# A change to a kernel

A Trainium2 kernel in Tile. Each change is traced through the code before it is run; then its result is given, and at the end why.

## The inputs

From the reference program:

~~~python
D_MODEL = 2048
BATCH = 1
SEQ = 128
DEPTH = 2
DEC_BATCH = 1
DEC_SEQ = 128
PAST_LEN = 128
GRID_W = 64
A_WIDTH = 1024
A_HEADS = 8
A_DK = A_WIDTH // A_HEADS
A_DV = A_WIDTH // A_HEADS
B_WIDTH = 1024
B_GROUPS = 4
B_CHUNK = 128
C_GROUPS = 4
SCAN_CHUNK = 64
D_FF = 5632
CONV_W = 3
N_HGRN_LAYERS = (DEPTH + 1) // 2
IN_WIDTH_0 = 5 * A_WIDTH + 2 * B_WIDTH
IN_SPLITS = (A_WIDTH, 2 * A_WIDTH, 3 * A_WIDTH, 4 * A_WIDTH, 5 * A_WIDTH, 5 * A_WIDTH + B_WIDTH)
EPS = 1e-6
kernel_name = 'hybrid_hgrn2_gmlp_fnet_convffn_diffusion_step'
_first_inputs = setup_inputs
_narrow_inputs = setup_inputs
~~~

The reference program's inputs, by name, type and shape:

~~~text
x_prompt: float32 [1, 128, 2048]
x_sample: float32 [1, 128, 2048]
state_l0_hgrn: float32 [1, 2, 8, 128, 128]
c: float32 [1, 2048]
c_ctx: float32 [2048]
mod_w_0: float32 [2048, 12288]
mod_b_0: float32 [12288]
norm1_0: float32 [2048]
w_in_0: float32 [2048, 7168]
hgrn_lb: float32 [2, 2, 1024]
hgrn_gnorm_0: float32 [128]
gmlp_vnorm_0: float32 [1024]
gmlp_ws_0: float32 [4, 128, 128]
gmlp_bs_0: float32 [4, 128]
w_out_0: float32 [2048, 2048]
norm2_0: float32 [2048]
ffn_up_0: float32 [2048, 11264]
ffn_conv_w_0: float32 [3, 11264]
ffn_conv_b_0: float32 [11264]
ffn_down_0: float32 [5632, 2048]
mod_w_1: float32 [2048, 12288]
mod_b_1: float32 [12288]
norm1_1: float32 [2048]
w_out_1: float32 [2048, 2048]
norm2_1: float32 [2048]
ffn_up_1: float32 [2048, 11264]
ffn_conv_w_1: float32 [3, 11264]
ffn_conv_b_1: float32 [11264]
ffn_down_1: float32 [5632, 2048]
final_norm: float32 [2048]
~~~

## The kernel

This version passes the check below. Parts that the changes do not touch are left out, as marked.

~~~python
from collections import deque
from contextlib import ExitStack
import numpy as np
import concourse.bass as bass
import concourse.tile as tile
from concourse import mybir
from concourse._compat import with_exitstack
F32 = mybir.dt.float32
F32R = mybir.dt.float32r
U8 = mybir.dt.uint8
AF = mybir.ActivationFunctionType
ALU = mybir.AluOpType
PSUM = bass.MemoryType.PSUM
P = 128
D = 2048
KD = D // P
T = 256
# ... lines 18 to 34 stand in the diff
SLOT_B = (0, 1, 2, 3, 12, 13, 14, 15)
SLOT_A = (4, 5, 6, 7, 8, 9, 10, 11)
class Stream:
    def __init__(self, nc, raw_pool, hl_pool):
        self.nc, self.hl_pool = nc, hl_pool
        self.pools = {"raw": raw_pool}
        self.order = {"raw": [], "early": []}
        self.steps = []
        self.units = []
        self.bg = deque()
        self.tails = deque()
        self.soon = deque()
        self.flags = set()
    def unit(self, ap, steps, pool="raw"):
        u = len(self.units)
        self.units.append([ap, len(steps), None, pool, len(self.order[pool])])
        self.order[pool].append(u)
        for s in steps:
            s["u"] = u
            self.steps.append(s)
    def call(self, fn):
        self.steps.append(dict(kind="call", fn=fn))
    def run(self):
        nc = self.nc
        todo = [s for s in self.steps if s["kind"] == "main"]
        state = dict(split=0, dma=0)
# ... lines 61 to 71 stand in the diff
            loads()
        def split_next():
            s = todo[state["split"]]
            if s["u"] >= state["dma"]:
                return False
            raw = self.units[s["u"]][2]
# ... lines 78 to 89 left out
        done = 0
        loads()
        for s in self.steps:
            if s["kind"] == "call":
                s["fn"]()
            elif s["kind"] == "ahead":
                while state["split"] < done + s["n"] and split_next():
                    pass
            elif s["kind"] == "raw":
                loaded(s)
                s["fn"](self.units[s["u"]][2])
# ... lines 101 to 109 stand in the diff
                while "w" not in s:
                    if not split_next():
                        self.soon.popleft()()
                if s["pre"]:
                    s["pre"]()
                s["fn"](*s.pop("w"))
# ... lines 116 to 131 left out
    def hurry(self):
        while self.soon:
            self.soon.popleft()()
# ... lines 135 to 141 left out
def backbone_kernel(ctx: ExitStack, tc: tile.TileContext, a: dict):
    nc = tc.nc
    const = ctx.enter_context(tc.tile_pool(name="const", bufs=1))
    raw_pool = ctx.enter_context(tc.tile_pool(name="raw", bufs=RAW_BUFS))
    hl_pool = ctx.enter_context(tc.tile_pool(name="hl", bufs=HL_BUFS))
# ... lines 147 to 153 stand in the diff
        return acc_pool.tile([P, 512], F32, tag="acc", name="acc")
    X = const.tile([P, KD, T], F32, name="X")
    H = const.tile([P, KD, 512], F32R, name="H")
    held = {}
    late = {}
# ... lines 159 to 173 stand in the diff
    st = Stream(nc, raw_pool, hl_pool)
    def open_g0():
        held["G0"] = const.tile([P, 16, 512], F32R, tag="g0", name="G0")
    def g0(i):
        return held["G0"][:, i]
# ... lines 179 to 211 stand in the diff
        nc.scalar.activation(out=lbt, in_=lbt, func=AF.Exp)
        nc.vector.tensor_add(out=top, in0=lbt[:, 0], in1=lbt[:, 1])
        nc.vector.reciprocal(out=top, in_=top)
        nc.vector.tensor_mul(out=lb[:, 0], in0=lbt[:, 0], in1=top)
# ... lines 216 to 264 stand in the diff
        if mod_todo:
            _, ap, step = mod_todo.popleft()
            st.unit(ap, [step])
# ... lines 268 to 276 left out
    def add_square(t):
        if t == 0:
            stat["late"] = []
        if t >= 12:
            sq = late["pool"].tile([P, T], F32, tag="sq4", name="sq4", bufs=4)
# ... lines 282 to 284 left out
        sq = tmp.tile([P, T], F32, tag="sq", name="sq")
# ... lines 286 to 315 left out
    def sum_tokens(x, first, last):
        if first:
            stat["ps"] = misc()
        for g in range(2):
            nc.tensor.matmul(
                stat["ps"][:, g : g + 1],
                lhsT=x[:, g * P : (g + 1) * P],
                rhs=ones[:, 0:1],
                start=(first and g == 0),
# ... lines 325 to 335 stand in the diff
            ps = misc()
            across(ps, d)
            nc.scalar.copy(out=rstd, in_=ps[:, 0:T])
        return rows
    def set_amul(gain, sec, k0=0, n=KD):
        nc.vector.scalar_tensor_tensor(
            out=amul[:, :, k0 : k0 + n],
            in0=mods[:, sec, :, k0 : k0 + n],
            scalar=1.0,
            in1=vec(gain + k0, n).unsqueeze(1).to_broadcast([P, 2, n]),
            op0=ALU.add,
            op1=ALU.mult,
        )
    def put_norm(gain, sec=None, ahead=HL_BUFS):
        rows = []
        def sums():
            st.flush()
            if sec is not None:
                set_amul(gain, sec)
            parts = [ssum] + stat["late"]
# ... lines 356 to 366 stand in the diff
        n = src.shape[-1]
        nc.scalar.copy(out=out[:, 0:n], in_=src)
        nc.vector.tensor_tensor(
            out=out[:, n : 2 * n], in0=src, in1=out[:, 0:n].bitcast(F32), op=ALU.subtract
        )
    def make_h(kt, shift):
        h = tmp.tile([P, T], F32, tag="h", name="h")
        (nc.vector if kt < 2 else nc.gpsimd).tensor_tensor(
            out=h, in0=X[:, kt], in1=rstd, op=ALU.mult
        )
        for g in range(2):
            s = slice(g * P, (g + 1) * P)
            nc.vector.tensor_scalar(
                out=h[:, s],
                in0=h[:, s],
                scalar1=amul[:, g, kt : kt + 1],
                scalar2=mods[:, shift, g, kt : kt + 1],
                op0=ALU.mult,
                op1=ALU.add,
            )
        split(H[:, kt], h)
# ... lines 388 to 395 left out
    def t_products(ps, wh, wl, rhs, kts, first, last):
        for j in range(4):
            b, jj = divmod(j, 2)
            c = slice(j * P, (j + 1) * P)
            for i, kt in enumerate(kts):
                for n, (w, xs) in enumerate(((wh, HI), (wh, LO), (wl, HI))):
                    nc.tensor.matmul(
# ... lines 403 to 407 left out
                        skip_group_check=True,
                    )
    def n_products(ps, wh, wl, rhs, kts, first, last):
        for g in range(2):
            hi, lo = slice(g * P, (g + 1) * P), slice(T + g * P, T + (g + 1) * P)
            for i, kt in enumerate(kts):
                for n, (xs, w) in enumerate(((hi, wh), (hi, wl), (lo, wh))):
                    nc.tensor.matmul(
                        ps[g][:, :],
                        lhsT=rhs(kt)[:, xs],
                        rhs=w[:, i, :],
                        start=(kt == first and n == 0),
                        stop=(kt == last and n == 2),
# ... lines 421 to 427 stand in the diff
                    ps.clear()
                    ps.extend(acc() for _ in range(2))
                products(ps, wh, wl, rhs, kts, first, last)
                if kts[1] == last:
                    end(ps)
            steps.append(
                dict(kind="main", half=half, fn=fn, pre=(lambda kts=kts: pre(kts)) if pre else None)
            )
        st.unit(ap, steps)
    def put_group(weight, index, nk, products, rhs, end, pre=None, after=None):
        ps = []
# ... lines 439 to 443 left out
    def hk(kt):
        return H[:, kt]
    def put_mixers():
        cur = {}
        class sp:
            @staticmethod
            def tile(*args, **kw):
                return held["mixers"].tile(*args, **{"bufs": 1, **kw})
        def begin():
# ... lines 453 to 458 stand in the diff
            "p (b w d h t) -> p b w d h t", b=2, w=2, d=2, h=2
        )
        def store(out, ps, spill, func, queue=st.bg, front=False):
            for b in range(2):
                o = out[:, b * 512 : (b + 1) * 512]
                if spill is not None:
                    nc.vector.tensor_tensor(out=o, in0=ps[b], in1=spill[:, b], op=ALU.add)
                else:
                    nc.scalar.activation(out=o, in_=ps[b], func=func or AF.Copy)
            if spill is not None and func is not None:
                todo = (lambda: nc.scalar.activation(out=out, in_=out, func=func), None)
                if front:
                    queue.extendleft(reversed(todo))
                else:
                    queue.extend(todo)
        def end_z(pair):
            def end(ps, spill=None):
# ... lines 476 to 501 left out
            def end(ps, spill=None):
                if block:
                    st.until(("uses", name))
                t = cur[name] = sp.tile([P, 4, T], F32, tag=name, name=name)
                cur[name + " block"] = block
                store(t.rearrange("p j t -> p (j t)"), ps, spill, func, st.bg if name == "q" else st.tails, name == "ga")
            return end
        def end_v(block):
            def end(ps, spill=None):
                if block:
                    st.until(("uses", "v"))
                v = cur["v"] = sp.tile([P, 2, 512], F32, tag="v", name="v")
                store(v.rearrange("p g n -> p (g n)"), ps, spill, None)
                queue_pair(2 * block)
# ... lines 516 to 523 left out
        def queue_head(pair, hh, pt):
# ... lines 525 to 529 left out
            scale = float(P) ** -0.5
# ... lines 531 to 536 left out
            def part(g, d):
                return slice((2 * g + d) * P, (2 * g + d + 1) * P)
            def scan():
                s0 = alloc("s0", [P, 2, P])
                nc.scalar.dma_start(out=s0, in_=a["s0"][h])
                B = alloc("B", [P, 2, T])
                for d in range(2):
# ... lines 544 to 550 stand in the diff
                        op1=ALU.add,
                    )
            def diffs():
                Dt, E = alloc("D", [P, 2, T]), alloc("E", [P, 2, T])
                for d in range(2):
                    b = chunks(t["B"][:, d])
                    ref, end = (31, 32)[d], (63, 0)[d]
# ... lines 558 to 574 left out
            def scaled():
                nc.gpsimd.tensor_tensor(out=t["D"], in0=K, in1=t["D"], op=ALU.mult)
                nc.gpsimd.tensor_tensor(out=t["E"], in0=K, in1=t["E"], op=ALU.mult)
                for d in range(2):
                    nc.vector.scalar_tensor_tensor(
                        out=Z[:, d], in0=q, scalar=scale, in1=Z[:, d], op0=ALU.mult, op1=ALU.mult
                    )
                for d in range(2):
                    nc.vector.scalar_tensor_tensor(
                        out=K[:, d], in0=q, scalar=scale, in1=t["B"][:, d], op0=ALU.mult, op1=ALU.mult
# ... lines 585 to 591 stand in the diff
                        nc.tensor.transpose(kt[:, part(g, d)], t["E"][:, d, s], ident)
                        for ch in range(2):
                            o0 = 64 * ch
                            e, l = (0, 32) if d == 0 else (32, 0)
                            for j0, jn, i0 in ((0, 64, l), (e, 32, e)):
                                j0, i0 = o0 + j0, o0 + i0
                                nc.tensor.matmul(
                                    ps[j0 : j0 + jn, part(g, d).start + i0 : part(g, d).start + i0 + 32],
                                    lhsT=t["D"][:, d, g * P + j0 : g * P + j0 + jn],
                                    rhs=Z[:, d, g * P + i0 : g * P + i0 + 32],
                                    start=True,
# ... lines 603 to 609 stand in the diff
                S1 = alloc("S1", [P, 4, P])
                S2 = alloc("S2", [P, 2, P])
                for g in range(2):
# ... lines 613 to 620 left out
                for d in range(2):
                    end = (63, 0)[d]
                    first, second = 64 * d + end, 64 * (1 - d) + end
# ... lines 624 to 665 left out
                t["sq"] = tmp.tile([P, T], F32, tag="sq", name="osq")
# ... lines 667 to 708 left out
        def end_vb(block):
            def end(ps, spill=None):
# ... lines 711 to 716 left out
                def stats(g):
                    vv = vvs[g]
                    vs = sp.tile([P, 2], F32, tag="vs", name="vs", bufs=2)
                    for i in range(2):
                        sq = tmp.tile([P, T], F32, tag="h", name="vsq")
# ... lines 722 to 729 left out
                def mix(i):
                    m = misc()
                    gi = 2 * block + i
                    for ct in range(2):
                        for g in range(2):
                            c0 = i * T + ct * P
                            o0 = ct * T + g * P
# ... lines 737 to 743 stand in the diff
                    for ct in range(2):
                        j = 2 * i + ct
                        b8 = 4 * block + j
                        y = tmp.tile([P, T], F32, tag="h", name="y")
                        for g in range(2):
                            nc.vector.scalar_tensor_tensor(
# ... lines 750 to 756 stand in the diff
                        nc.gpsimd.tensor_tensor(out=y, in0=y, in1=u4[:, j], op=ALU.mult)
                        split(g0(SLOT_B[b8]), y)
                for f, i in ((stats, 0), (stats, 1), (mix, 0), (mix, 1)):
                    st.tails.extend((lambda f=f, i=i: f(i), None))
                st.flag(("uses", "u"), st.tails)
            return end
# ... lines 763 to 770 left out
        spill = const.tile([P, N_SPILL, 2, 512], F32, tag="g0", name="spill")
        pss = [[] for _ in range(N_SPILL)]
        def to_spill(i, first):
            def end(ps):
                for b in range(2):
                    if first:
                        nc.scalar.copy(out=spill[:, i, b], in_=ps[b])
                    else:
                        nc.vector.tensor_tensor(
# ... lines 780 to 818 stand in the diff
                for j in range(4):
                    t = 4 * cg + j
                    for g in range(2):
                        s = slice(g * P, (g + 1) * P)
                        z = ps[j // 2][:, (j % 2) * T + g * P : (j % 2) * T + (g + 1) * P]
                        nc.vector.scalar_tensor_tensor(
                            out=X[:, t, s],
                            in0=z,
                            scalar=mods[:, sec, g, t : t + 1],
                            in1=X[:, t, s],
                            op0=ALU.mult,
                            op1=ALU.add,
                        )
                    if square:
                        add_square(t)
            put_group(
# ... lines 835 to 839 left out
                end,
                None,
                after if cg == 0 else None,
# ... lines 843 to 857 stand in the diff
                    c[:, P:T].rearrange("p (r t) -> p r t", r=2),
                    z[:, P:T].rearrange("p (r t) -> p r t", r=2),
                    64,
# ... lines 861 to 872 stand in the diff
            return c
        base_up = 0
# ... lines 875 to 881 stand in the diff
                    zs, cv = [], {}
                    for b in range(2):
                        z = late["pool"].tile([P, 2, T], F32, tag="z", name="z", bufs=3)
                        nc.scalar.copy(out=z.rearrange("p j t -> p (j t)"), in_=ps[b])
                        zs += [z[:, 0], z[:, 1]]
                    def task(j):
                        cv[j] = conv(zs[j], tile0 + 2 * gi + j % 2 + (NFT if j >= 2 else 0))
                    def gate(j):
# ... lines 890 to 896 stand in the diff
                    a["up"][layer],
                    base_up,
                    KD,
# ... lines 900 to 932 stand in the diff
            ab = late["pool"].tile([P, 512], F32, tag="z", name="ab", bufs=3)
            a3 = late["pool"].tile([P, P], F32, tag="a3", name="a3")
            nc.scalar.copy(out=ab[:, 0:256], in_=ps[:, 0:256])
            nc.gpsimd.memset(ab[:, 256:257], 0.0)
            nc.scalar.copy(out=ab[:, 257:512], in_=ps[:, 257:512])
# ... lines 938 to 940 left out
        def stage2(n, ab, a3):
            cg, g = divmod(n, 2)
            y = misc()
            for i, (l, r, sgn) in enumerate(
                (
                    (ab[:, 0:128], ab[:, 256:384], 1),
                    (ab[:, 128:256], ab[:, 384:512], 1),
                    (a3, ab[:, 256:384], 2),
                    (ab[:, 128:256], ab[:, 384:512], 2),
# ... lines 950 to 957 stand in the diff
            nc.vector.tensor_tensor(
                out=held["G0"][:, 4 * cg : 4 * cg + 4, T + g * P : T + (g + 1) * P],
                in0=yv,
                in1=out_h.bitcast(F32),
                op=ALU.subtract,
            )
        def fn():
            st.flush()
            prev = None
            for kt in range(4):
                make_h(kt, 6)
            for n in range(9):
                now = stage1(n) if n < 8 else None
                for kt in range(2 * n + 4, min(KD, 2 * n + 6)):
                    make_h(kt, 6)
                if prev:
                    stage2(n - 1, *prev)
                prev = now
        st.call(fn)
    def finish():
        for kt in range(KD):
            if kt % 3 < 2:
                nc.vector.scalar_tensor_tensor(
                    out=X[:, kt], in0=X[:, kt], scalar=vec(C_FIN + kt), in1=rstd, op0=ALU.mult, op1=ALU.mult
                )
            else:
                nc.scalar.mul(X[:, kt], X[:, kt], vec(C_FIN + kt))
                nc.gpsimd.tensor_tensor(out=X[:, kt], in0=X[:, kt], in1=rstd, op=ALU.mult)
            if kt % 2 == 1:
# ... lines 987 to 1009 stand in the diff
    def reload_x():
        st.flush()
        phase.close()
        open_late()
        nc.scalar.dma_start(out=X, in_=a["x"])
    put_projection(a["w_out"][0], KD, g0, 2, True, after=reload_x)
# ... lines 1016 to 1028 left out
    put_norm(None, ahead=0)
    st.call(finish)
    st.run()
def _host(inputs):
# ... lines 1033 to 1035 left out
    def units(w, order):
        k, n = w.shape[0], len(order)
        w = w[:, order].reshape(k // 512, 4, P, n // 512, 512)
        return np.ascontiguousarray(w.transpose(3, 0, 2, 1, 4)).reshape(-1, P, 2048)
    a = {}
    cst = []
    for l in range(2):
# ... lines 1043 to 1051 stand in the diff
    a["cond"] = np.stack([per_channel(x["c_ctx"]), per_channel(x["c"][0])], 1)
    a["cst"] = np.concatenate(cst, 1)
    assert a["cst"].shape == (P, N_CST)
    a["x"] = np.concatenate(
        [x[n][0].reshape(P, KD, P).transpose(2, 1, 0) for n in ("x_prompt", "x_sample")], 2
    )
    a["s0"] = x["state_l0_hgrn"][0].transpose(1, 2, 0, 3)
    a["wsT"] = x["gmlp_ws_0"].transpose(2, 0, 1)
    a["bs"] = np.broadcast_to(x["gmlp_bs_0"][None], (P, 4, P))
    plain = np.arange(D)
    mod = []
# ... lines 1063 to 1069 stand in the diff
    A = 1024
    order = []
    for b in range(2):
# ... lines 1073 to 1081 left out
    rows = np.empty(D, np.int64)
# ... lines 1083 to 1091 left out
    ups, downs = [], []
    for l in range(2):
        order = []
        for i in range(NFT // 2):
# ... lines 1096 to 1103 stand in the diff
    same = (j // 64) == (i // 64)
    fwd, bwd = same & (j <= i), same & (j >= i)
    a["cmask"] = np.concatenate([fwd, bwd, fwd, bwd], 1).astype(np.float32)
    ang = 2 * np.pi * ((j * i) % P) / P
    a["pos"] = (np.stack([np.cos(ang), -np.sin(ang), np.sin(ang)], 1) / 256).astype(np.float32)
# ... lines 1109 to 1124 left out
    for name, shape in _OUTS.items():
# ... lines 1126 to 1133 left out
~~~

## The check

Each version is built for the chip and then run in the instruction-level simulator with its race detector on. The run must end, and the outputs must be finite and agree with the reference within bounds. A version can fail by a data race, a semaphore race, a deadlock, NaN or inf, wrong values, a read of memory that it has not written, or a refusal by the build. The simulator fills memory that was never written with NaN and refuses most reads of bytes that still belong to an earlier tile. Tile gives a tile its slot at its first write; tiles of one tag take their slots in the order in which the code first writes them, while other ready work may be reordered; a deadlock over slots is found when the kernel is built.

## Change 1, to the kernel above

~~~diff
--- before.py
+++ after.py
@@ -18,17 +18,20 @@
 HEADS = 8
 FF = 5632
 NFT = FF // P
-HALF_TILES = (24, 20)
+CUTS = (16, 16, 12)
 EPS = 1e-6
 N_SPILL = 7
+CHUNKS = (2, 2, 4, 4, 4)
 RAW_BUFS = 4
-HL_BUFS = 3
+EARLY_BUFS = 4
+HL_BUFS = 4
 ACC_BUFS = 4
-MISC_BUFS = 4
+FILL = (2, 2)
+DVE_MODS = set()
+MISC_BUFS = 3
 C_N1, C_N2, C_FIN = (0, 32), (16, 48), 64
 C_MODB = 80
-C_CW = C_MODB + 2 * 96
-C_LB = C_CW + 2 * 88 * 4
+C_LB = C_MODB + 2 * 96
 C_GN = C_LB + 32
 C_VN = C_GN + 1
 N_CST = C_VN + 8
@@ -61,11 +64,11 @@
         def loads():
             while state["dma"] < len(self.units):
                 u = self.units[state["dma"]]
-                before = u[4] - RAW_BUFS
+                before = u[4] - (RAW_BUFS if u[3] == "raw" else EARLY_BUFS)
                 if before >= 0 and self.units[self.order[u[3]][before]][1]:
                     break
                 u[2] = self.pools[u[3]].tile([P, 2048], F32, tag=u[3], name=u[3])
-                nc.sync.dma_start(out=u[2], in_=u[0])
+                nc.sync.dma_start(out=u[2][:, : u[0].shape[-1]], in_=u[0])
                 state["dma"] += 1
         def used(s):
             self.units[s["u"]][1] -= 1
@@ -101,9 +104,11 @@
                 used(s)
             elif s["kind"] == "pieces":
                 loaded(s)
-                pieces = s["fn"](self.units[s["u"]][2])
+                pieces, end = s["fn"](self.units[s["u"]][2])
                 self.soon.extend(pieces[:-1])
                 self.soon.append(lambda f=pieces[-1], s=s: (f(), used(s)))
+                if end:
+                    self.soon.append(end)
             else:
                 while state["split"] < min(len(todo), done + HL_BUFS) and split_next():
                     pass
@@ -147,7 +152,10 @@
     tmp = ctx.enter_context(tc.tile_pool(name="tmp", bufs=2))
     acc_pool = ctx.enter_context(tc.tile_pool(name="acc", bufs=ACC_BUFS, space=PSUM))
     misc_pool = ctx.enter_context(tc.tile_pool(name="misc", bufs=MISC_BUFS, space=PSUM))
+    mod_pool = ctx.enter_context(tc.tile_pool(name="modacc", bufs=1, space=PSUM))
     phase = ExitStack()
+    def mod_bank():
+        return mod_pool.tile([P, 512], F32, tag="modacc", name="modacc")
     def misc():
         return misc_pool.tile([P, 512], F32, tag="misc", name="misc")
     def acc():
@@ -159,15 +167,10 @@
     cst = const.tile([P, N_CST], F32, name="cst")
     mods = const.tile([P, 12, 2, KD], F32, name="mods")
     amul = const.tile([P, 2, KD], F32, name="amul")
-    cs = const.tile([P, KD, 32], F32, name="cs")
-    bsb = const.tile([P, 4, P], F32, name="bsb")
-    wsT = const.tile([P, 4, P], F32, name="wsT")
+    cs = const.tile([P, KD, 35], F32, name="cs")
+    unit = const.tile([P, 40], F32, name="unit")
     ident = const.tile([P, P], F32, name="ident")
-    pos = const.tile([P, 3, P], F32, name="pos")
     ones = const.tile([P, P], F32, name="ones")
-    cmask = const.tile([P, 512], U8, name="cmask")
-    smask = const.tile([P, T], F32, name="smask")
-    zeros = const.tile([P, P], F32R, name="zeros")
     lb = const.tile([P, 2, 2, HEADS], F32, name="lb")
     ssum = const.tile([P, T], F32, name="ssum")
     rstd = const.tile([P, T], F32, name="rstd")
@@ -179,33 +182,20 @@
     def vec(c, n=1):
         return cst[:, c : c + n]
     def setup():
-        cond = tmp.tile([P, 2, KD], F32, tag="cond", name="cond", bufs=1)
+        early = st.pools["early"]
+        cond = early.tile([P, 2, KD], F32, tag="cond", name="cond", bufs=1)
         nc.sync.dma_start(out=cond, in_=a["cond"])
-        nc.scalar.dma_start(out=cst[:, :C_CW], in_=a["cst"][:, :C_CW])
-        for i in range(2):
-            nc.scalar.dma_start(out=X[:, 8 * i : 8 * i + 8], in_=a["x"][:, 8 * i : 8 * i + 8])
-        nc.scalar.dma_start(out=ident, in_=a["ident"])
+        nc.sync.dma_start(out=cst, in_=a["cst"])
+        nc.sync.dma_start(out=ident, in_=a["ident"])
+        for i in range(4):
+            nc.sync.dma_start(out=X[:, 4 * i : 4 * i + 4], in_=a["x"][:, 4 * i : 4 * i + 4])
         nc.gpsimd.memset(cs, 0.0)
         nc.gpsimd.memset(ones, 1.0)
-        for g in range(2):
-            nc.scalar.activation(out=cs[:, :, g], in_=cond[:, g], func=AF.Silu)
-    cm = []
-    def load_mixers():
-        for t, name in ((cst[:, C_CW:], "cst"), (wsT, "wsT"), (pos, "pos"), (bsb, "bs")):
-            src = a[name][:, C_CW:] if name == "cst" else a[name]
-            nc.scalar.dma_start(out=t, in_=src)
-        cm.append(tmp.tile([P, 512], F32, tag="cm", name="cm", bufs=1))
-        nc.scalar.dma_start(out=cm[0], in_=a["cmask"])
-    def setup_mixers():
-        nc.gpsimd.tensor_copy(out=cmask, in_=cm[0])
-        nc.gpsimd.tensor_scalar(
-            out=zeros, in0=ident, scalar1=0.0, scalar2=None, op0=ALU.mult
-        )
-        nc.gpsimd.memset(smask, 1.0)
-        nc.gpsimd.memset(smask.rearrange("p (c t) -> p c t", t=64)[:, :, 0:1], 0.0)
+        nc.gpsimd.memset(unit, 0.0)
+        nc.gpsimd.memset(unit[:, 8:9], 1.0)
         raw_lb = vec(C_LB, 32).rearrange("p (d j h) -> p d j h", d=2, j=2)
-        top = tmp.tile([P, 2, HEADS], F32, tag="lbtop", name="top", bufs=1)
-        lbt = tmp.tile([P, 2, 2, HEADS], F32, tag="lbt", name="lbt", bufs=1)
+        top = early.tile([P, 2, HEADS], F32, tag="lbtop", name="top", bufs=1)
+        lbt = early.tile([P, 2, 2, HEADS], F32, tag="lbt", name="lbt", bufs=1)
         nc.vector.tensor_max(out=top, in0=raw_lb[:, :, 0], in1=raw_lb[:, :, 1])
         for j in range(2):
             nc.vector.tensor_sub(out=lbt[:, j], in0=raw_lb[:, :, j], in1=top)
@@ -216,49 +206,150 @@
         nc.vector.tensor_scalar(
             out=lb[:, 1], in0=lb[:, 0], scalar1=-1.0, scalar2=1.0, op0=ALU.mult, op1=ALU.add
         )
-    def mod_bias(s, cg):
-        b = C_MODB + 16 * s + 4 * cg
-        return vec(b, 4).unsqueeze(1).to_broadcast([P, 2, 4])
-    def mod_on_pe(s, cg):
+        for g in range(2):
+            nc.scalar.activation(out=cs[:, :, 3 + 4 * g], in_=cond[:, g], func=AF.Silu)
+        for i in range(4):
+            sq = early.tile([P, 4 * T], F32, tag="xsq", name="xsq", bufs=1)
+            x4 = X[:, 4 * i : 4 * i + 4].rearrange("p k t -> p (k t)")
+            nc.scalar.activation(out=sq, in_=x4, func=AF.Square)
+            nc.vector.tensor_add(out=sq[:, 0:512], in0=sq[:, 0:512], in1=sq[:, 512:1024])
+            if i == 0:
+                nc.vector.tensor_add(out=ssum, in0=sq[:, 0:T], in1=sq[:, T:512])
+            else:
+                for k in range(2):
+                    nc.vector.tensor_add(out=ssum, in0=ssum, in1=sq[:, k * T : (k + 1) * T])
+        sum_tokens(ssum, True, True)
+        norm_rows()()
+    mx = {}
+    def setup_mixers(pool):
+        for name, shape in (("wsT", [P, 4, P]), ("bs", [P, 4, P]), ("cmask", [P, 512])):
+            t = mx[name] = pool.tile(shape, F32, tag=name, name=name)
+            nc.sync.dma_start(out=t, in_=a[name])
+        t = mx["mask"] = pool.tile([P, 512], U8, tag="mask", name="mask")
+        nc.gpsimd.tensor_copy(out=t, in_=mx["cmask"])
+        t = mx["zeros"] = pool.tile([P, P], F32R, tag="zeros", name="zeros")
+        nc.gpsimd.tensor_scalar(out=t, in0=ident, scalar1=0.0, scalar2=None, op0=ALU.mult)
+        t = mx["starts"] = pool.tile([P, T], F32, tag="starts", name="starts")
+        nc.gpsimd.memset(t, 1.0)
+        nc.gpsimd.memset(t.rearrange("p (c t) -> p c t", t=64)[:, :, 0:1], 0.0)
+    def mod_close(ps, n, rows, store):
+        ms = tmp.tile([P, 512], F32, tag="ms", name="ms")
+        nc.scalar.copy(out=ms[:, : n * P], in_=ps[:, : n * P])
+        def close():
+            col = misc()
+            for c in range(n):
+                cc = slice(c * P, (c + 1) * P)
+                nc.tensor.transpose(col[:, cc], ms[:, cc], ident)
+            store(col[:, : n * P].rearrange("p (c j r) -> p r c j", j=4, r=32)[:, 0:rows])
+        st.soon.append(close)
+    def mod_first(kt0, n):
         ps = []
-        def unit(u):
+        width = n * P
+        per = 2048 // width
+        steps = KD // per
+        def store(col):
+            out = mods[:, 0:2, :, kt0 : kt0 + n]
+            for g in range(2):
+                nc.vector.tensor_reduce(
+                    out=out[:, :, g], in_=col[:, 4 * g : 4 * g + 2], op=ALU.add, axis=mybir.AxisListType.X
+                )
+            bias = vec(C_MODB, 32).rearrange("p (s k) -> p s k", s=2)[:, :, kt0 : kt0 + n]
+            for g in range(2):
+                nc.vector.tensor_tensor(out=out[:, :, g], in0=out[:, :, g], in1=bias, op=ALU.add)
+        def unit(s, u):
             def fn(raw):
-                if u == 0:
-                    st.hurry()
-                    ps.append(misc())
+                if s == 0 and u == 0:
+                    ps.append(mod_bank())
+                for k in range(per):
+                    j = k % 4
+                    nc.tensor.matmul(
+                        ps[0][32 * j : 32 * j + 32, :width],
+                        lhsT=cs[:, per * u + k, 3 - s : 35 - s],
+                        rhs=raw[:, width * k : width * (k + 1)],
+                        start=(s == 0 and u == 0 and k < 4),
+                        stop=(s == 1 and u == steps - 1 and k >= per - 4),
+                    )
+                if s == 1 and u == steps - 1:
+                    mod_close(ps[0], n, 8, store)
+            return fn
+        i0 = kt0 * 2
+        for s in range(2):
+            for u in range(steps):
+                yield a["mod0"][i0 + s * steps + u], [dict(kind="raw", fn=unit(s, u))]
+    def mod_section(s):
+        ps = []
+        begun = set()
+        left = [4]
+        def add(j, w, x, last=False):
+            if not ps:
+                ps.append(mod_bank())
+            nc.tensor.matmul(
+                ps[0][32 * j : 32 * j + 32, :],
+                lhsT=w,
+                rhs=x,
+                start=j not in begun,
+                stop=last,
+                skip_group_check=True,
+            )
+            begun.add(j)
+        def done():
+            left[0] -= 1
+            if not left[0]:
+                mod_close(ps[0], 4, 8, store)
+        def store(col):
+            out = mods[:, s].rearrange("p g (r c) -> p (g r) c", c=4)
+            nc.vector.tensor_reduce(out=out, in_=col, op=ALU.add, axis=mybir.AxisListType.X)
+            nc.vector.tensor_tensor(
+                out=mods[:, s],
+                in0=mods[:, s],
+                in1=vec(C_MODB + 16 * s, 16).unsqueeze(1).to_broadcast([P, 2, KD]),
+                op=ALU.add,
+            )
+        def on_pe(cg, u):
+            def fn(raw):
                 for j in range(4):
-                    nc.tensor.matmul(
-                        ps[0][32 * j : 32 * j + 32, :],
-                        lhsT=cs[:, 4 * u + j, :],
-                        rhs=raw[:, 512 * j : 512 * j + 512],
-                        start=(u == 0),
-                        stop=(u == 3),
-                    )
-                if u < 3:
-                    return
-                ms = tmp.tile([P, 512], F32, tag="ms", name="ms", bufs=1)
-                nc.scalar.copy(out=ms, in_=ps[0])
-                def close():
-                    col = misc()
-                    for c in range(4):
-                        cc = slice(c * P, (c + 1) * P)
-                        nc.tensor.transpose(col[:, cc], ms[:, cc], ident)
-                    out = mods[:, s, :, 4 * cg : 4 * cg + 4]
-                    nc.vector.tensor_reduce(
-                        out=out,
-                        in_=col.rearrange("p (c j r) -> p r c j", j=4, r=32)[:, 0:2],
-                        op=ALU.add,
-                        axis=mybir.AxisListType.X,
-                    )
-                    nc.vector.tensor_tensor(out=out, in0=out, in1=mod_bias(s, cg), op=ALU.add)
-                st.soon.append(close)
+                    w = cs[:, 4 * u + j, 3 - cg : 35 - cg]
+                    add(j, w, raw[:, 512 * j : 512 * j + 512], u == 3)
+                if u == 3:
+                    done()
             return fn
-        return [dict(kind="raw", fn=unit(u)) for u in range(4)]
+        def on_dve(cg, u, acc):
+            def piece(raw, k):
+                if not acc:
+                    acc.append(tmp.tile([P, 2, 512], F32, tag="macc", name="macc", bufs=2))
+                w = raw[:, 512 * k : 512 * k + 512]
+                for g in range(2):
+                    o, c = acc[0][:, g], cs[:, 4 * u + k, 3 + 4 * g : 4 + 4 * g]
+                    if u == 0 and k == 0:
+                        nc.vector.tensor_scalar_mul(o, w, c)
+                    else:
+                        nc.vector.scalar_tensor_tensor(
+                            out=o, in0=w, scalar=c, in1=o, op0=ALU.mult, op1=ALU.add
+                        )
+            def finish():
+                for g in range(2):
+                    r = 4 * g + cg
+                    add(2 * (cg % 2) + g, unit[:, 8 - r : 40 - r], acc[0][:, g], True)
+                done()
+            def fn(raw):
+                out = [lambda k=k: piece(raw, k) for k in range(4)]
+                return out, finish if u == 3 else None
+            return fn
+        for cg in range(4):
+            acc = []
+            dve = 4 * s + cg in DVE_MODS
+            for u in range(4):
+                f = dict(kind="pieces", fn=on_dve(cg, u, acc)) if dve else dict(kind="raw", fn=on_pe(cg, u))
+                yield s, a["mod"][16 * (s - 2) + 4 * cg + u], f
+    def split_half(raw, h):
+        w = [late["pool"].tile([P, 2, 512], F32R, tag=t, name=t) for t in ("mh", "ml")]
+        r = raw[:, h * 1024 : (h + 1) * 1024].rearrange("p (k n) -> p k n", k=2)
+        nc.scalar.copy(out=w[0], in_=r)
+        nc.vector.tensor_tensor(out=w[1], in0=r, in1=w[0].bitcast(F32), op=ALU.subtract)
+        return w
     def mod_units():
         for s in range(2, 12):
-            for cg in range(4):
-                for u, step in enumerate(mod_on_pe(s, cg)):
-                    yield s, a["mod"][16 * s + 4 * cg + u], step
+            yield from mod_section(s)
     mod_todo = deque(mod_units())
     mod_rate = [0.0, 0.0]
     def put_mod():
@@ -325,11 +416,6 @@
                 stop=(last and g == 1),
                 skip_group_check=True,
             )
-    def first_square(t):
-        sq = tmp.tile([P, T], F32, tag="sq", name="sq")
-        nc.scalar.activation(out=ssum if t == 0 else sq, in_=X[:, t], func=AF.Square)
-        if t > 0:
-            nc.gpsimd.tensor_tensor(out=ssum, in0=ssum, in1=sq, op=ALU.add)
     def norm_rows():
         d = spread(rsqrt_mean(stat["ps"][:, 0:2], D, 2))
         def rows():
@@ -356,11 +442,11 @@
             for i, x in enumerate(parts):
                 sum_tokens(x, i == 0, i == len(parts) - 1)
             rows.append(norm_rows())
-        for _ in range(2):
+        for _ in range(FILL[0]):
             put_mod()
         st.steps.append(dict(kind="ahead", n=ahead))
         st.call(sums)
-        for _ in range(2):
+        for _ in range(FILL[1]):
             put_mod()
         st.call(lambda: rows[0]())
     def split(out, src):
@@ -421,7 +507,7 @@
                     )
     def put_unit(ap, kt0, first, last, products, rhs, ps, end, pre=None):
         steps = []
-        for half in range(2):
+        for half in range(ap.shape[-1] // 1024):
             kts = (kt0 + 2 * half, kt0 + 2 * half + 1)
             def fn(wh, wl, kts=kts):
                 if kts[0] == first:
@@ -453,6 +539,7 @@
             st.hurry()
             early.close()
             held["mixers"] = phase.enter_context(tc.tile_pool(name="mixers", bufs=1))
+            setup_mixers(held["mixers"])
             cur["p"] = sp.tile([P, 512], F32, tag="p", name="ptile")
             nc.gpsimd.memset(cur["p"], 0.0)
         zk = X.rearrange("p k t -> p (k t)").rearrange(
@@ -544,7 +631,7 @@
                     step = 1 if d == 0 else -1
                     nc.vector.tensor_tensor_scan(
                         out=B[:, d, ::step],
-                        data0=smask,
+                        data0=mx["starts"],
                         data1=Z[:, d, ::step],
                         initial=0.0,
                         op0=ALU.mult,
@@ -585,7 +672,7 @@
                     )
             def scores():
                 ps, kt = misc(), misc()
-                nc.tensor.matmul(ps[:, :], lhsT=zeros, rhs=H[:, 0], start=True, stop=True)
+                nc.tensor.matmul(ps[:, :], lhsT=mx["zeros"], rhs=H[:, 0], start=True, stop=True)
                 for g in range(2):
                     for d in range(2):
                         s = slice(g * P, (g + 1) * P)
@@ -603,7 +690,7 @@
                                     stop=True,
                                     skip_group_check=True,
                                 )
-                nc.vector.copy_predicated(out=cur["p"], mask=cmask, data=ps)
+                nc.vector.copy_predicated(out=cur["p"], mask=mx["mask"], data=ps)
                 nc.scalar.copy(out=alloc("KT", [P, 512]), in_=kt)
             def states():
                 u = misc(), misc()
@@ -737,7 +824,7 @@
                             nc.tensor.matmul(
                                 m[:, o0 : o0 + P],
                                 lhsT=vvs[g][:, c0 : c0 + P],
-                                rhs=wsT[:, gi, :],
+                                rhs=mx["wsT"][:, gi, :],
                                 start=True,
                                 stop=True,
                             )
@@ -750,7 +837,7 @@
                                 out=y[:, g * P : (g + 1) * P],
                                 in0=m[:, ct * T + g * P : ct * T + (g + 1) * P],
                                 scalar=vec(C_VN + b8),
-                                in1=bsb[:, gi],
+                                in1=mx["bs"][:, gi],
                                 op0=ALU.mult,
                                 op1=ALU.add,
                             )
@@ -780,39 +867,38 @@
                             out=spill[:, i, b], in0=ps[b], in1=spill[:, i, b], op=ALU.add
                         )
             return end
-        for s in range(4):
-            waiting = deque(first_mods(s + 1)) if s < 3 else deque()
-            if s == 3:
+        kt0 = 0
+        for s, n in enumerate(CHUNKS):
+            final = s == len(CHUNKS) - 1
+            waiting = deque() if final else deque(mod_first(kt0 + n, CHUNKS[s + 1]))
+            every = -(-len(waiting) // (N_SPILL - 2))
+            if final:
                 st.call(begin)
             for i in range(N_SPILL):
                 products, end = order[i]
-                done = to_spill(i, s == 0) if s < 3 else lambda ps, i=i, end=end: end(ps, spill[:, i])
-                put_unit(
-                    a["w_in"][4 * i + s], 4 * s, 4 * s, 4 * s + 3, products, hk, pss[i], done
+                done = (
+                    (lambda ps, i=i, end=end: end(ps, spill[:, i])) if final else to_spill(i, s == 0)
                 )
-                if s == 2 and i == 0:
-                    st.call(load_mixers)
-                if s == 3 and i == 0:
-                    st.call(setup_mixers)
-                for _ in range(2 if i in (1, 2, 3) else 1):
+                ap = a["w_in"][4 * i + kt0 // 4]
+                if n == 2:
+                    ap = ap[:, 512 * (kt0 % 4) : 512 * (kt0 % 4) + 1024]
+                put_unit(ap, kt0, kt0, kt0 + n - 1, products, hk, pss[i], done)
+                for _ in range(every):
                     if waiting:
                         st.unit(*waiting.popleft(), pool="early")
                         if not waiting:
-                            st.call(lambda s=s: st.soon.extend(stage_h(s + 1)))
-                if s == 3:
+                            st.call(lambda k=kt0 + n, m=CHUNKS[s + 1]: st.soon.extend(stage_h(k, m)))
+                if final:
                     share_mods()
             assert not waiting
+            kt0 += n
         st.call(open_g0)
         for i in range(N_SPILL, len(order)):
             products, end = order[i]
             put_group(a["w_in"], 4 * i, KD, products, hk, end)
-    def first_mods(cg):
-        for s in range(2):
-            for u, step in enumerate(mod_on_pe(s, cg)):
-                yield a["mod"][16 * s + 4 * cg + u], [step]
-    def stage_h(s):
-        out = [lambda: set_amul(C_N1[0], 1, 4 * s, 4)]
-        return out + [lambda kt=kt: make_h(kt, 0) for kt in range(4 * s, 4 * s + 4)]
+    def stage_h(kt0, n):
+        out = [lambda: set_amul(C_N1[0], 1, kt0, n)]
+        return out + [lambda kt=kt: make_h(kt, 0) for kt in range(kt0, kt0 + n)]
     def put_projection(weight, nk, rhs, sec, square, base=0, after=None):
         for cg in range(4):
             def end(ps, cg=cg):
@@ -843,15 +929,18 @@
             )
     def open_late():
         late["pool"] = ctx.enter_context(tc.tile_pool(name="late", bufs=2))
-        late["G1"] = late["pool"].tile([P, 8, 512], F32R, name="G1", bufs=1)
+        late["cw"] = late["pool"].tile([P, 2 * 88 * 4], F32, name="cw", bufs=1)
+        nc.sync.dma_start(out=late["cw"], in_=a["cw"])
+        late["pos"] = late["pool"].tile([P, 3, P], F32, name="pos", bufs=1)
+        nc.sync.dma_start(out=late["pos"], in_=a["pos"])
     def put_ffn(layer):
-        def gk(i):
-            return g0(i) if i < 16 else late["G1"][:, i - 16]
-        cw0 = C_CW + layer * 88 * 4
+        cw0 = layer * 88 * 4
+        def tap(c):
+            return late["cw"][:, c : c + 1]
         def conv(z, ft):
             c = late["pool"].tile([P, T], F32, tag="c", name="c", bufs=5)
             w = cw0 + 4 * ft
-            nc.scalar.activation(out=c, in_=z, func=AF.Identity, scale=vec(w + 1), bias=vec(w + 3))
+            nc.scalar.activation(out=c, in_=z, func=AF.Identity, scale=tap(w + 1), bias=tap(w + 3))
             views = [
                 (c[:, 0:P], z[:, 0:P], P),
                 (
@@ -861,12 +950,12 @@
                 ),
             ]
             for co, zi, n in views:
-                for tap, o, i in ((0, slice(1, n), slice(0, n - 1)), (2, slice(0, n - 1), slice(1, n))):
+                for i, to, of in ((0, slice(1, n), slice(0, n - 1)), (2, slice(0, n - 1), slice(1, n))):
                     nc.vector.scalar_tensor_tensor(
-                        out=co[..., o],
-                        in0=zi[..., i],
-                        scalar=vec(w + tap),
-                        in1=co[..., o],
+                        out=co[..., to],
+                        in0=zi[..., of],
+                        scalar=tap(w + i),
+                        in1=co[..., to],
                         op0=ALU.mult,
                         op1=ALU.add,
                     )
@@ -875,7 +964,7 @@
         base_down = 0
         tile0 = 0
         pre = pre_h(6 * layer + 3)
-        for half, nt in enumerate(HALF_TILES):
+        for part, nt in enumerate(CUTS):
             for gi in range(nt // 2):
                 def end(ps, gi=gi, tile0=tile0):
                     st.flush()
@@ -890,7 +979,7 @@
                         sg = late["pool"].tile([P, T], F32, tag="sg", name="sg", bufs=2)
                         nc.scalar.activation(out=sg, in_=cv[j], func=AF.Silu)
                         nc.gpsimd.tensor_tensor(out=sg, in0=sg, in1=cv[j + 2], op=ALU.mult)
-                        split(gk(2 * gi + j), sg)
+                        split(g0(2 * gi + j), sg)
                     for f, j in ((task, 0), (task, 2), (gate, 0), (task, 1), (task, 3), (gate, 1)):
                         st.bg.extend((lambda f=f, j=j: f(j), None))
                 put_group(
@@ -900,33 +989,28 @@
                     t_products,
                     hk,
                     end,
-                    pre if half == 0 and gi == 0 else None,
+                    pre if part == 0 and gi == 0 else None,
                 )
                 base_up += 4
             put_mods_through(6 * layer + 5)
-            put_projection(a["down"][layer], nt, gk, 6 * layer + 5, half == 1, base_down)
+            put_projection(a["down"][layer], nt, g0, 6 * layer + 5, part == 2, base_down)
             base_down += nt
             tile0 += nt
     def put_fourier():
+        d = []
         def dft(raw):
-            raw = raw.rearrange("p (k n) -> p k n", k=4)
-            d = late["G1"]
-            nc.scalar.copy(out=d[:, 4:8], in_=raw)
-            nc.vector.tensor_tensor(
-                out=d[:, 0:4], in0=raw, in1=d[:, 4:8].bitcast(F32), op=ALU.subtract
-            )
+            d.extend(split_half(raw, h) for h in range(2))
         st.unit(a["dft"], [dict(kind="raw", fn=dft)])
         def stage1(n):
             cg, g = divmod(n, 2)
             ps = acc()
             hi, lo = slice(g * P, (g + 1) * P), slice(T + g * P, T + (g + 1) * P)
-            d = late["G1"]
             for k in range(4):
-                for m, (xs, w) in enumerate(((hi, 4), (lo, 4), (hi, 0))):
+                for m, (xs, w) in enumerate(((hi, 0), (lo, 0), (hi, 1))):
                     nc.tensor.matmul(
                         ps[:, :],
                         lhsT=H[:, 4 * cg + k, xs],
-                        rhs=d[:, w + k],
+                        rhs=d[k // 2][w][:, k % 2],
                         start=(k == 0 and m == 0),
                         stop=(k == 3 and m == 2),
                     )
@@ -950,8 +1034,8 @@
                 )
             ):
                 c = slice(i * P, (i + 1) * P)
-                nc.tensor.matmul(y[:, c], lhsT=l, rhs=pos[:, 0], start=True, stop=False)
-                nc.tensor.matmul(y[:, c], lhsT=r, rhs=pos[:, sgn], start=False, stop=True)
+                nc.tensor.matmul(y[:, c], lhsT=l, rhs=late["pos"][:, 0], start=True, stop=False)
+                nc.tensor.matmul(y[:, c], lhsT=r, rhs=late["pos"][:, sgn], start=False, stop=True)
             yv = y.rearrange("p (i n) -> p i n", i=4)
             out_h = held["G0"][:, 4 * cg : 4 * cg + 4, g * P : (g + 1) * P]
             nc.scalar.copy(out=out_h, in_=yv)
@@ -987,23 +1071,11 @@
                 eng = nc.sync if kt % 4 == 1 else nc.scalar
                 eng.dma_start(out=a["out_y"][:, kt - 1 : kt + 1], in_=X[:, kt - 1 : kt + 1])
     early = ExitStack()
-    st.pools["early"] = early.enter_context(tc.tile_pool(name="early", bufs=RAW_BUFS))
+    st.pools["early"] = early.enter_context(tc.tile_pool(name="early", bufs=EARLY_BUFS))
     setup()
-    for t in range(KD):
-        first_square(t)
-    first = {}
-    def first_h():
-        first["rows"]()
-        st.soon.extend(stage_h(0))
-        st.hurry()
-    for n, (ap, steps) in enumerate(first_mods(0)):
+    for n, (ap, steps) in enumerate(mod_first(0, CHUNKS[0])):
         st.unit(ap, steps, pool=("raw", "early")[n % 2])
-        if n == 5:
-            st.call(lambda: sum_tokens(ssum, True, True))
-        if n == 6:
-            st.call(lambda: first.update(rows=norm_rows()))
-    st.steps.append(dict(kind="ahead", n=2))
-    st.call(first_h)
+    st.call(lambda: (st.soon.extend(stage_h(0, CHUNKS[0])), st.hurry()))
     mod_rate[0] = 1.0
     put_mixers()
     put_mods_through(2)
@@ -1043,9 +1115,11 @@
         cst += [per_channel(x[f"norm1_{l}"]), per_channel(x[f"norm2_{l}"])]
     cst.append(per_channel(x["final_norm"]))
     cst += [per_channel(x[f"mod_b_{l}"]) for l in range(2)]
+    cw = []
     for l in range(2):
         taps = np.concatenate([x[f"ffn_conv_w_{l}"], x[f"ffn_conv_b_{l}"][None]], 0)
-        cst.append(taps.reshape(4, 2 * NFT, P).transpose(2, 1, 0).reshape(P, -1))
+        cw.append(taps.reshape(4, 2 * NFT, P).transpose(2, 1, 0).reshape(P, -1))
+    a["cw"] = np.concatenate(cw, 1)
     cst.append(x["hgrn_lb"].reshape(2, 2, HEADS, P).transpose(3, 0, 1, 2).reshape(P, 32))
     cst.append(x["hgrn_gnorm_0"].reshape(P, 1))
     cst.append(per_channel(x["gmlp_vnorm_0"]))
@@ -1063,7 +1137,14 @@
     for l in range(2):
         w = x[f"mod_w_{l}"]
         mod += [units(w[:, D * i : D * (i + 1)], plain) for i in range(6)]
-    a["mod"] = np.concatenate(mod, 0)
+    a["mod"] = np.concatenate(mod[2:], 0)
+    mod, c0 = [], 0
+    for n in CHUNKS:
+        for i in range(2):
+            w = x["mod_w_0"][:, D * i + c0 : D * i + c0 + n * P].reshape(-1, 16 // n, P, n * P)
+            mod.append(w.transpose(0, 2, 1, 3).reshape(-1, P, 2048))
+        c0 += n * P
+    a["mod0"] = np.concatenate(mod, 0)
     head = np.arange(P)
     def cols(base, tiles):
         return np.concatenate([base + P * t + head for t in tiles])
@@ -1096,8 +1177,8 @@
             order += [cols(0, (2 * i, 2 * i + 1)), cols(FF, (2 * i, 2 * i + 1))]
         ups.append(units(x[f"ffn_up_{l}"], np.concatenate(order)))
         w = x[f"ffn_down_{l}"]
-        cut = HALF_TILES[0] * P
-        downs.append(np.concatenate([units(w[:cut], plain), units(w[cut:], plain)]))
+        cuts = np.cumsum(CUTS[:-1]) * P
+        downs.append(np.concatenate([units(v, plain) for v in np.split(w, cuts)]))
     a["up"], a["down"] = np.stack(ups), np.stack(downs)
     a["ident"] = np.eye(P, dtype=np.float32)
     j, i = np.arange(P)[:, None], np.arange(P)[None, :]
~~~

### Trace

1. The hunks, in order.
- Constants: `CUTS` (16, 16, 12), `CHUNKS` (2, 2, 4, 4, 4), `HL_BUFS` 4, `MISC_BUFS` 3, `C_LB = C_MODB + 192`.
- Stream: a per-pool limit in `loads`, partial-width DMA, a pair returned by "pieces".
- Pools: `modacc`, one PSUM buffer.
- Const tiles: `cs` is 35 wide, `unit` is new, mixer constants move to `mx`.
- `setup`: early-pool tiles, the square sum and norm moved in.
- Modulation: `mod_close`, `mod_first`, `mod_section`, `split_half`.
- Spill loop over `CHUNKS`, with `stage_h(kt0, n)`.
- Late: `cw`, `pos`, tags `mh`/`ml`; G1 is gone; three FFN parts use `g0`.
- Host: `cw`, `mod0`, shifted `mod`, split `downs`.

2. PSUM banks. acc 4 + misc 3 + modacc 1 = 8 tiles of 512 fp32, and the Trainium skill gives 8 banks of that size. Does misc lose a needed buffer? Before, the modulation sum held one misc tile over four units, leaving 3 for the rest. Now it holds `modacc`, so the same 3 remain.

3. `mod_first` placement. Silu lands in `cs[:, :, 3 + 4 * g]`, columns 3 and 7; the memset zeroes the rest. Window `3 - s : 35 - s` puts group g in row 4g + s: s=0 gives rows 0 and 4, s=1 gives 1 and 5. `store` reads rows `4 * g : 4 * g + 2`, shape [P,2,n,4], reduced to [P,2,n], which is `out[:, :, g]`. It fits.

4. `mod_first` accumulation. For n=2: width 256, per 8, two units per s; k=0..7 goes to quadrant k%4. Only s=0, u=0, k<4 has start, one per quadrant; stop falls at s=1, u=1, k=4..7. For n=4: per 4, four units. The skill says `first_mm` clears the bank by written quadrants, so starting quadrant 1 does not harm quadrant 0. The copy takes only `ps[:, : n * P]`, all written.

5. Host `mod0`. `reshape(-1, 16 // n, P, n * P)` gives n units per section, 2n per chunk. `i0 = kt0 * 2` therefore starts at 0, 4, 8, 16, 24. Contraction tile `per * u + k` matches the reshape order.

6. `mod_section`. Row is 4g + cg; window `3 - cg : 35 - cg` spans 0:32 at cg=3. `j not in begun` starts each quadrant once, at cg=0, u=0. Stop at each u==3 does not end adding: the skill says `last_mm` has no observable effect, and `skip_group_check=True` is given. The bank is read when `left` reaches 0, after 16 units. `"p g (r c) -> p (g r) c"` has strides 16 and 4, so it merges, and row 4g+cg goes to tiles 4cg..4cg+3. Index `16 * (s - 2) + 4 * cg + u` ends at 159 of 160. `DVE_MODS` is empty, so the DVE path and the "pieces" change never execute.

7. Could two users want `modacc` at once? `mod_first` chunks are all consumed before `begin`; sections start with `share_mods` in the final chunk and are popped in order. The next bank write follows the copy in `mod_close`. Without the removed hurry, two `ms` tiles may be pending; `bufs=2` covers that.

8. `setup`. `cond`, `cst`, `ident`, X are loaded before use; `ones` is set before `sum_tokens`. The square tile is 1024 wide: folded to 512, then two adds of 256, covering four channel tiles per trip; trip 0 writes `ssum`. `cst` counts 80 + 192 + 32 + 1 + 8 = 313, equal to `N_CST`.

9. Half-width units. For kt0=0 the slice is 0:1024, for kt0=2 it is 1024:2048. `ap.shape[-1] // 1024` gives one step with half 0, so the split should read raw columns 0:1024, those the DMA wrote. The split body is left out. `kts[1] == last` is 1 == 1 on chunk 0, so `end` fires.

10. `stage_h` timing. Chunk 0: four waiting units, `every` = 1, empty at i=3; three main steps remain for close, amul and two `make_h`. Chunk 1: eight waiting, `every` = 2, empty at i=3; three main steps remain for close, amul, h4..h7, six tasks. Is H[:, 7] written before chunk 2's second main step? At two tasks per main step all six are done; at one, h7 is late. The draining lines are left out. The old code had six tasks and four mains, then reads of the last tile one main later, so one pop after each main alone would have failed there. The rate is not fixed by that, and this stays open.

11. FFN parts. `g0(2 * gi + j)` reaches 15 for 16 tiles and 11 for 12, within G0's 16. Could a later part's gates overwrite G0 before the down matmuls read it? Those gates are traced after the down steps, and Tile tracks write-after-read. Must the last gate be traced before its tile is read? With 12 tiles, tiles 10, 11 are read at the sixth down step; `bg` holds 12 entries, the last gate being the eleventh. Formerly 20 tiles gave ten steps, which one pop per main alone would also have missed. Same hidden drain, also open.

12. `downs`: `np.split` at 2048 and 4096 rows gives 16, 16, 12 units, and `base_down += nt` steps alike. `cw` is 704 columns on both sides; `cw0` drops the old base correctly.

13. Moved mixer constants. `setup_mixers` runs in `begin`, after `early.close()`, and writes `wsT`, `bs`, `mask`, `zeros`, `starts` before the final chunk's ends read them. `late["cw"]` and `late["pos"]` are loaded in `open_late`, before any FFN or Fourier step. The sync DMAs there wait for accesses already traced.

14. `split_half`: two calls, tags `mh` and `ml` with the pool's two buffers each. `d[k // 2][w][:, k % 2]` selects k=0..3; the products are hi·hi, lo·hi, hi·lo as before. All four tiles stay live in four slots.

15. Slots. HL splits run at most four ahead with four buffers. A blocked early load waits for an early unit four back, whose step precedes it, so no cycle appears.

16. Space. HL grows 8 KiB, `ms` 2; constants leave const (about 10 KiB) and `cm` leaves tmp. In the late phase `mh`/`ml` total 16 KiB, equal to G1, and `cw` + `pos` add 4.3. Net growth is about 2 KiB late and about 6 with mixers; the full mixer total cannot be formed.

17. Weighing. No printed line gives a certain fault. The riskiest new access is the read of H[:, 7] in chunk 2; `st.soon.extend(stage_h(k, m))` places its writer, and only the unseen drain rate decides whether it comes in time. A miss there would be a read of unwritten memory, with a space refusal next. The forecast is a pass.

Verdict before the run: it passes the check (chance of passing: 66 in 100).

### Result

The version passed the check.

## Why change 1 passed

A near version read memory that it had not written, or went out of bounds:

~~~text
RuntimeError: Attempt to read data for psum tensor modacc_16666 (id: 271) accessed memory that's potentially conflicting with
  - modacc_14448 (line 157, id: 235)
~~~

From that version to this one:

~~~diff
--- before.py
+++ after.py
@@ -24,8 +24,9 @@
 CHUNKS = (2, 2, 4, 4, 4)
 RAW_BUFS = 4
-HL_BUFS = 3
+EARLY_BUFS = 4
+HL_BUFS = 4
 ACC_BUFS = 4
 FILL = (2, 2)
-DVE_MODS = {44,45,46,47}
+DVE_MODS = set()
 MISC_BUFS = 3
 C_N1, C_N2, C_FIN = (0, 32), (16, 48), 64
@@ -64,5 +65,5 @@
             while state["dma"] < len(self.units):
                 u = self.units[state["dma"]]
-                before = u[4] - RAW_BUFS
+                before = u[4] - (RAW_BUFS if u[3] == "raw" else EARLY_BUFS)
                 if before >= 0 and self.units[self.order[u[3]][before]][1]:
                     break
@@ -209,5 +210,5 @@
             nc.scalar.activation(out=cs[:, :, 3 + 4 * g], in_=cond[:, g], func=AF.Silu)
         for i in range(4):
-            sq = early.tile([P, 4 * T], F32, tag="xsq", name="xsq", bufs=2)
+            sq = early.tile([P, 4 * T], F32, tag="xsq", name="xsq", bufs=1)
             x4 = X[:, 4 * i : 4 * i + 4].rearrange("p k t -> p (k t)")
             nc.scalar.activation(out=sq, in_=x4, func=AF.Square)
@@ -280,9 +281,9 @@
         begun = set()
         left = [4]
-        def add(j, cols, w, x, last=False):
+        def add(j, w, x, last=False):
             if not ps:
                 ps.append(mod_bank())
             nc.tensor.matmul(
-                ps[0][32 * j : 32 * j + 32, cols],
+                ps[0][32 * j : 32 * j + 32, :],
                 lhsT=w,
                 rhs=x,
@@ -309,5 +310,5 @@
                 for j in range(4):
                     w = cs[:, 4 * u + j, 3 - cg : 35 - cg]
-                    add(j, slice(0, 512), w, raw[:, 512 * j : 512 * j + 512], u == 3)
+                    add(j, w, raw[:, 512 * j : 512 * j + 512], u == 3)
                 if u == 3:
                     done()
@@ -327,8 +328,7 @@
                         )
             def finish():
-                for j in range(4):
-                    g, cols = j // 2, slice(256 * (j % 2), 256 * (j % 2) + 256)
+                for g in range(2):
                     r = 4 * g + cg
-                    add(j, cols, unit[:, 8 - r : 40 - r], acc[0][:, g, cols], True)
+                    add(2 * (cg % 2) + g, unit[:, 8 - r : 40 - r], acc[0][:, g], True)
                 done()
             def fn(raw):
@@ -1072,5 +1072,5 @@
                 eng.dma_start(out=a["out_y"][:, kt - 1 : kt + 1], in_=X[:, kt - 1 : kt + 1])
     early = ExitStack()
-    st.pools["early"] = early.enter_context(tc.tile_pool(name="early", bufs=RAW_BUFS))
+    st.pools["early"] = early.enter_context(tc.tile_pool(name="early", bufs=EARLY_BUFS))
     setup()
     for n, (ap, steps) in enumerate(mod_first(0, CHUNKS[0])):
~~~

The place most easily broken is `nc.scalar.copy(out=ms[:, : n * P], in_=ps[:, : n * P])`. For a section it reads all 512 columns of all four 32-row quadrants, so every one of them must be written in that tile first; `modacc` has one buffer, so the same bank held the previous tile.

In this version `DVE_MODS = set()` sends all four column groups through `on_pe`. There `add` runs for j 0 to 3 and writes `ps[0][32 * j : 32 * j + 32, :]` with a 512-wide operand, so the whole bank is covered.

The near version had `{44,45,46,47}`, which is `4 * s + cg` for s = 11 and every cg, so no `on_pe` matmul touched that section. Its `finish` used `slice(256 * (j % 2), 256 * (j % 2) + 256)`: quadrants 0 and 2 got columns 0:256, quadrants 1 and 3 got 256:512, the same for each cg. Half of each quadrant stayed unwritten.

The message reports a read of one `modacc` tile conflicting with an earlier `modacc` tile, which fits; that it was section 11 is likely, as the message does not name it. The rule, a refused read of an earlier tile's bytes, comes from the stated check and the message.

The new `finish` targets `2 * (cg % 2) + g` at full width, which would cover all four quadrants over the groups. It never executes here (not run).

On a chip. No chip run of this version is shown, and a pass in the simulator leaves that open.

The trace in hindsight. The deciding step is 6: it found `DVE_MODS` empty and each quadrant started once. It did not, however, test that the section's copy reads only written columns; step 4 did that for `mod_first` alone, and the last step named `H[:, 7]` as the riskiest access instead. The pass settles, in the simulator, the doubts left open in step 10 (`H[:, 7]` before chunk 2's second main step), step 11 (the last gate before the sixth down step) and step 16 (space). Steps 9, 10 and 11 rested on left-out lines: the split body and the draining of `soon` and `bg`.

To carry over. When partial sums are spread over quadrants of a reused PSUM bank, list for each path and each mix of paths which quadrant and columns are written, and check that together they cover everything the evacuating copy reads.
